# A change to a kernel

A Trainium2 kernel in raw Bass. Each change is traced through the code before it is run; then its result is given, and at the end why.

## The inputs

From the reference program:

~~~python
D_MODEL = 1024
BATCH = 1
SEQ = 512
DEPTH = 2
ATTN_HEADS = 8
ATTN_HEAD_DIM = 64
ATTN_WIDTH = ATTN_HEADS * ATTN_HEAD_DIM
IDX_HEADS = 4
IDX_HEAD_DIM = 64
MAX_TOPK = 256
Q_BLOCK = 128
HGRN_HEADS = 4
HGRN_KEY_DIM = 128
HGRN_VAL_DIM = 128
HGRN_F_WIDTH = HGRN_HEADS * HGRN_KEY_DIM
HGRN_WIDTH = HGRN_HEADS * HGRN_VAL_DIM
HGRN_CHUNK = 64
D_FF = -(-8 * D_MODEL // (3 * 256)) * 256
ROPE_THETA = 10000.0
EPS = 1e-6
IN_WIDTHS = (ATTN_WIDTH, ATTN_WIDTH, ATTN_WIDTH,
             IDX_HEADS * IDX_HEAD_DIM, IDX_HEAD_DIM, IDX_HEADS,
             HGRN_F_WIDTH, HGRN_F_WIDTH, HGRN_WIDTH, HGRN_WIDTH,
             D_MODEL, D_MODEL)
D_IN = sum(IN_WIDTHS)
DEPTH_2 = 1
N_META = 16
GRID_W = 64
HEAD_DIM = 64
A_HEADS = 8
A_KV_HEADS = 2
A_GROUP = A_HEADS // A_KV_HEADS
A_WIDTH = A_HEADS * HEAD_DIM
A_KV_WIDTH = A_KV_HEADS * HEAD_DIM
B_HEADS = 4
B_VDIM = 2 * HEAD_DIM
B_WIDTH = B_HEADS * B_VDIM
MIX_WIDTH = A_WIDTH + B_WIDTH
_drawn_inputs = setup_inputs
def setup_inputs(seed=0):
    out = dict(first_inputs(seed))
    for name, value in second_inputs(seed + 1).items():
        if name != "x":
            out[name + "_2"] = value
    return out
def setup_inputs(seed=0):
    import zlib
    import numpy as np
    out = dict(_drawn_inputs(seed))
    spreads = {}
    factors = {'norm_mix': 4.128,
     'norm_ffn': 3.59,
     'q_norm': 8.0,
     'k_norm': 8.0,
     'hgrn_norm': 8.0,
     'hgrn_lower_bound': 4.838,
     'a_q_norm_g_2': 8.0,
     'a_k_norm_g_2': 8.0,
     'b_lambda_q2_2': 21.706,
     'b_lambda_k2_2': 64.0,
     'meta_tokens_2': 3.763,
     'b_q_norm_g_2': 8.0,
     'b_k_norm_g_2': 8.0,
     'b_lambda_q1_2': 5.399,
     'b_lambda_k1_2': 8.0,
     'b_subln_g_2': 8.0,
     'ffn_norm_g_2': 8.0}
    for name, (base, spread) in spreads.items():
        noise = np.random.default_rng([zlib.crc32(name.encode()), seed]).standard_normal(out[name].shape)
        drawn = base * np.exp(spread * noise) if base else spread * noise
        out[name] = __import__('jax').numpy.asarray(drawn.astype(out[name].dtype))
    for name, factor in factors.items():
        out[name] = (out[name] * factor).astype(out[name].dtype)
    return out
~~~

## The kernel

This version passes the check below. Parts that the changes do not touch are left out, as marked.

~~~python
from contextlib import ExitStack
import numpy as np
import concourse.bass as bass
from concourse import mybir
F32 = mybir.dt.float32
F32R = mybir.dt.float32r
I32 = mybir.dt.int32
ACT = mybir.ActivationFunctionType
ALU = mybir.AluOpType
AX = mybir.AxisListType
P = 128
D = 1024
T = 512
KT = D // P
# ... lines 15 to 22 left out
AH, AD = 8, 64
IH = 4
HH = 4
# ... lines 26 to 32 stand in the diff
BOFF = [0, 128, 384, 768]
BIG = 2.0 ** 63
C_ONES, C_IDENT, C_BLOCK, C_CAUSAL = (P * i for i in range(4))
# ... lines 36 to 42 left out
META = 16
TM = T + META
L2 = LAYERS
GRID = 64
# ... lines 47 to 53 left out
HALVES = (slice(0, HALF), slice(HALF, T))
# ... lines 55 to 67 left out
def weight_plan():
    chunks, tiles, ready, midway = [], [], {}, [0]
    def tile(name, bank, chunk_end=True):
# ... lines 71 to 73 left out
    def first_mixer(l):
        for i, n in enumerate(("ik", "iq0", "iq1", "q0", "q1", "q2", "q3", "k0", "k1", "k2", "k3")):
# ... lines 76 to 129 left out
    bank = dict(tiles)
    seq, before, last, used = {}, {}, {}, [0] * NB
    for n, b in tiles:
        before[n], last[b] = last.get(b), n
        seq[n] = used[b]
        used[b] += not counted_apart(n[1])
# ... lines 136 to 142 stand in the diff
PAIRS_A = 4
STEPS = TB * UNITS
# ... lines 145 to 157 left out
def program(nc, wst, xin, pos, cst, vec, cst2, meta, gates, out):
    chunks, index, ready, bankof, seq, before = weight_plan()
    ctx = ExitStack()
    with ctx:
# ... lines 162 to 176 left out
        WK = 107.25
# ... lines 178 to 182 left out
        iqk = sbt("iqk", WK + 48, 3, T)
# ... lines 184 to 236 left out
        ang, kk, rr, rc = (sbt(f"ang{i}", WK + 2 + 2 * i, T) for i in range(4))
        ps = ctx.enter_context(nc.psum_tensor("ps", [P, 8 * 512], F32))
# ... lines 239 to 245 stand in the diff
            return ps[:, at:at + TM]
        ones, ident, block, causal = (kc[:, P * i:P * i + P] for i in range(4))
        inv = kc[:, C_INV:C_INV + 1]
        eps = small[:, 127:128]
        def sem(name):
            return ctx.enter_context(nc.semaphore(name))
# ... lines 252 to 258 left out
        in_dma = sem("in_dma")
        pos_dma = sem("pos_dma")
        x_dma = [[sem(f"x_dma{half}{i}") for i in range(4)] for half in range(2)]
        cst_dma = sem("cst_dma")
# ... lines 263 to 268 stand in the diff
        sum_done = sem("sum_done")
        ms_done = sem("ms_done")
# ... lines 271 to 275 left out
        sin_ready = sem("sin_ready")
# ... lines 277 to 281 left out
        is_ready = sem("is_ready")
        relu_ready = sem("relu_ready")
        relu_used = sem("relu_used")
# ... lines 285 to 368 left out
        def taken(eng, name):
            l, n = name
            if n.startswith(("wo", "dn")):
                kind, i = n[:2], int(n[2])
                if i in tail(l, kind) and n[-1] != "b":
                    eng.wait_ge(x_half, l + 1)
                else:
                    eng.wait_ge(x_new, 8 * (2 * l + (kind == "dn")) + i + 1)
            elif n.startswith("ph"):
                eng.wait_ge(stage_used, 8 * l + int(n[2:]) + 1)
            elif n[0] == "g" and n[1].isdigit():
                eng.wait_ge(gs_ready, FT * l + int(n[1:]) + 1)
            elif n.startswith("u"):
                eng.wait_ge(act_ready, FT * l + int(n[1:]) + 1)
            else:
                eng.wait_ge(acc_free[bankof[name]], seq[name] + 1)
# ... lines 385 to 394 left out
        def _(eng):
# ... lines 396 to 408 left out
            eng.dma_start(kc[:, P:C_W], cst[:, P:C_W]).then_inc(cst_dma, 16)
# ... lines 410 to 424 left out
        def _(eng):
            rounds = len(chunks) // WSLOTS
            def split(c, s, landed):
                eng.wait_ge(w_dma[s], landed)
                eng.sem_inc(w_seen, 1)
                for i, part in enumerate((slice(0, 512), slice(512, 1024))):
# ... lines 431 to 433 left out
                    eng.tensor_tensor(w_lo[s][:, part], w_raw[s][:, part], w_hi[s][:, part].bitcast(F32), ALU.subtract)\
# ... lines 435 to 460 left out
            for n in range(2, 2 * L2 + 1, 2):
                ahead = index[(n // 2, "ik" if n < 2 * L2 else "qa0")] + 4
# ... lines 463 to 471 left out
        def _(eng):
            step, after = chain(eng, astep)
            eng.dma_start(kc[:, 0:P], cst[:, 0:P]).then_inc(in_dma, 16)
            eng.dma_start(vecs[:, :], vec).then_inc(in_dma, 16)
            eng.preload_act_table_set(LN_EXP)
# ... lines 477 to 490 stand in the diff
            def free(ins, name):
                ins.then_inc(acc_free[bankof[name]], 1)
            def square(n, j, half=None):
# ... lines 494 to 500 left out
                cols = slice(0, T) if half is None else HALVES[half]
# ... lines 502 to 505 left out
            def norm(n):
                squares(n)
                eng.preload_act_table_set(LN_EXP)
# ... lines 509 to 517 left out
            def first_norm():
                behind = {5: (0, 1), 6: (2, 3), 7: (4, 5, 6, 7)}
                first_squares(0, range(KT))
                for half, cols in enumerate(HALVES):
                    r = bank(6 + half, 0, HALF)
                    eng.wait_ge(ms_done, half + 1)
                    after(step(eng.activation(r, r, ACT.Ln, scale=1.0 / D, bias=eps)))
                    eng.activation(r, r, ACT.Exp, scale=-0.5).then_inc(rstd_ready, 1)
# ... lines 526 to 530 left out
            def normalise(n):
                square(n, 7, 0)
                for half, cols in enumerate(HALVES):
                    eng.wait_ge(ms_done, rstd_before(n) + half + 1)
                    after(step(eng.activation(rstd[:, cols], bank(6 + half, 0, HALF), ACT.Ln, scale=1.0 / D, bias=eps)))
                    eng.activation(rstd[:, cols], rstd[:, cols], ACT.Exp, scale=-0.5).then_inc(rstd_ready, 1)
# ... lines 537 to 548 left out
            def norm_behind(n):
# ... lines 550 to 561 left out
                eng.preload_act_table_set(LN_EXP)
                eng.wait_ge(ms_done, rstd_before(n) + 1)
                after(step(eng.activation(rstd[:, :], bank(6), ACT.Ln, scale=1.0 / D, bias=eps)))
                after(step(eng.activation(rstd[:, :], rstd[:, :], ACT.Exp, scale=-0.5)))
# ... lines 566 to 580 left out
            def head_norm_2(r):
# ... lines 582 to 585 left out
                after(step(eng.activation(rrs2[r % 2][:, 0:w], bank(6 + r % 2, 0, w), ACT.Ln, scale=1.0 / AD, bias=eps)))
                eng.activation(rrs2[r % 2][:, 0:w], rrs2[r % 2][:, 0:w], ACT.Exp, scale=-0.5).then_inc(rrs_ready, 1)
            for l in range(LAYERS):
                if l:
                    norm(2 * l)
# ... lines 591 to 596 stand in the diff
                        iw_rows = slice(AD, AD + IH)
                        eng.activation(iwt[iw_rows, :], a[iw_rows, :], ACT.Copy, scale=1.0 / 16).then_inc(iw_ready, 1)
                    free(eng.activation(raw[r % TURNS][:, :], a, ACT.Copy), (l, n))
                    taken(eng, (l, n))
# ... lines 601 to 607 stand in the diff
                def qk_copy(i):
                    r = i + 3
                    n = (l, f"q{i}" if i < 4 else f"k{i - 4}")
                    a = acc(n)
                    if r >= TURNS:
                        eng.wait_ge(rope_done, 11 * l + r - TURNS + 1)
                    free(eng.activation(raw[r % TURNS][:, :], a, ACT.Copy), n)
                    taken(eng, n)
                    exchange(11 * l + r, raw[r % TURNS])
                def qk_square(i):
                    r = i + 3
                    taken(eng, (l, f"q{i}" if i < 4 else f"k{i - 4}"))
# ... lines 620 to 622 left out
                def qk_norm(i):
                    eng.wait_ge(rms_ready, 8 * l + i + 1)
# ... lines 625 to 636 stand in the diff
                    qk_square(i)
                    if i:
# ... lines 639 to 647 left out
                def exps(p, lo, hi):
                    eng.wait_ge(negm_ready, 4 * l + p + 1)
                    for n in range(lo, hi):
                        b, i = n // 2, n % 2
                        x = p_sb[i][:, b, 0:NKEYS[b]]
                        eng.activation(x, x, ACT.Exp, scale=AD ** -0.5, bias=small[:, 8 + n:9 + n],
                                       accum_out=small[:, 32 + n:33 + n]).then_inc(p_exp, 1)
                def turned(p):
                    for b in range(TB):
# ... lines 657 to 659 left out
                        eng.activation(pt_sb[0][:, 0:b + 1, b * P:(b + 1) * P],
                                       bank(TURN_BANKS[b % 2][0], 0, NKEYS[b]).rearrange("p (k q) -> p k q", q=P),
# ... lines 662 to 680 left out
                eng.activation(xf[0], fl, ACT.Exp, scale=-1.0).then_inc(prep_a, 1)
                taken(eng, (l, "hg2"))
                taken(eng, (l, "hg3"))
                eng.wait_ge(prep_v, 2 * l + 1)
                if l:
                    for h in range(HH):
                        k = step(eng.activation(b_sb[:, h, :], xl[0][:, h, :], ACT.Ln,
                                                scale=lbv[3][:, h:h + 1], bias=small[:, 126:127]))
                eng.activation(xf[1], xf[0], ACT.Ln, bias=small[:, 126:127]).then_inc(prep_a, 1)
# ... lines 690 to 693 left out
                eng.activation(fl, fl, ACT.Exp, scale=-1.0).then_inc(prep_a, 1)
# ... lines 695 to 698 left out
                eng.preload_act_table_set(LN_EXP)
                def gate(i):
# ... lines 701 to 705 left out
                    taken(eng, (l, f"gate{i}"))
                    eng.dma_start(gates[g], gt[i % 2][:, :]).then_inc(gate_out[i % 2], 16)
                bl = b_sb[:, :, :].rearrange("p a b -> p (a b)")
                def decay(j):
                    eng.wait_ge(lvd, 9 * l + j)
                    if j <= LEVELS:
# ... lines 712 to 714 left out
                        step(eng.activation(xa, xa, ACT.Exp))
                        eng.activation(xb, bb, ACT.Exp).then_inc(lve, 1)
                    elif j == 8:
                        eng.wait_ge(lv_mm, 8 * l + 7)
                        eng.activation(xf[0], bl, ACT.Exp).then_inc(lve, 1)
                        totals = b_sb[:, :, :].rearrange("p h (n t) -> p (h n) t", t=P)[:, :, P - 1]
                        eng.activation(small[:, 96:112], totals, ACT.Exp).then_inc(et_ready, 1)
                    else:
                        eng.activation(xf[1], xf[1], ACT.Exp).then_inc(lve, 1)
# ... lines 724 to 736 left out
                for h in range(HH):
# ... lines 738 to 756 left out
                    k = step(eng.activation(ors[:, :], bank(6 + h % 2), ACT.Ln, scale=1.0 / P, bias=eps))
                    after(k)
                    eng.activation(ors[:, :], ors[:, :], ACT.Exp, scale=-0.5).then_inc(ors_ready, 1)
                split_y(6)
                split_y(7)
                def fetch(i):
# ... lines 763 to 765 left out
                    elif i == 0:
# ... lines 767 to 784 left out
                        fetch(i + 2)
                if l == LAYERS - 1:
# ... lines 787 to 792 stand in the diff
            eng.wait_ge(mm_ms, 1)
            after(step(eng.activation(small[:, 96:112], bank(7, 0, META), ACT.Ln, scale=1.0 / D, bias=eps)))
            eng.activation(small[:, 96:112], small[:, 96:112], ACT.Exp, scale=-0.5).then_inc(mm_rs, 1)
            eng.wait_ge(lam_sum, 1)
            eng.activation(small[:, 50:52], bank(7, 64, 2), ACT.Exp).then_inc(lam_exp, 1)
            squares(2 * L2)
            eng.preload_act_table_set(LN_EXP)
            normalise(2 * L2)
            eng.dma_start(kc2[:, :], cst2).then_inc(in2_dma, 16)
            for r in range(len(R2_NAMES)):
# ... lines 803 to 814 left out
                taken(eng, n)
# ... lines 816 to 826 left out
            taken(eng, (L2, "vam"))
# ... lines 828 to 834 left out
            def exps(t):
# ... lines 836 to 838 left out
                for i in range(2):
                    s, col = 2 * t + i, 8 * (u % 2) + 2 * b + i
                    eng.wait_ge(nm2_ready, s + 1)
                    eng.activation(pe[u % 2][:, 2 * b + i, :], score_tile(u, i), ACT.Exp,
# ... lines 843 to 854 left out
            def turned_meta(u):
                rows = 2 * META if u < PAIRS_A else META
                eng.wait_ge(tm_ready, u + 1)
                eng.activation(ptm[0:rows, :], bank(6)[0:rows, :], ACT.Copy).then_inc(tm_taken, 1)
# ... lines 859 to 876 left out
            def result_norm(h):
                eng.wait_ge(oms2_ready, h + 1)
                after(step(eng.activation(ors2[:, :], bank(6), ACT.Ln, scale=1.0 / P, bias=eps)))
                eng.activation(ors2[:, :], ors2[:, :], ACT.Exp, scale=-0.5).then_inc(ors2_ready, 1)
# ... lines 881 to 905 left out
        def _(eng):
# ... lines 907 to 910 left out
            eng.wait_ge(in_dma, 32)
            lbv = [small[:, 64 + 4 * i:68 + 4 * i] for i in range(8)]
# ... lines 913 to 915 left out
            def norm(n, between={}):
                g = V_NORM + 8 * n
                for half, cols in enumerate(HALVES):
                    eng.wait_ge(rstd_ready, rstd_before(n) + half + 1)
                    done = tiles_before(n) + 8 * half
                    for j in range(KT + 1):
# ... lines 922 to 926 left out
                        if j:
                            i = j - 1
                            eng.wait_ge(hi_ready, done + i + 1)
                            eng.tensor_tensor(h_lo[:, i, cols], htb[i % 2][:, cols], h_hi[:, i, cols].bitcast(F32),
                                              ALU.subtract).then_inc(h_ready, 1)
# ... lines 932 to 940 left out
                       .then_inc(first_sum, 1)
            def first_norm():
# ... lines 943 to 948 stand in the diff
                            if j >= 2:
                                eng.wait_ge(h_ready, 8 * half + j - 1)
                            eng.scalar_tensor_tensor(bank(4 + j % 2, 0, HALF), x_sb[:, j, cols], vecs[:, j:j + 1],
                                                     bank(6 + half, 0, HALF), ALU.mult, ALU.mult).then_inc(ht_ready, 1)
                        if j:
                            i = j - 1
                            eng.wait_ge(hi_ready, 8 * half + i + 1)
                            eng.tensor_tensor(h_lo[:, i, cols], bank(4 + i % 2, 0, HALF), h_hi[:, i, cols].bitcast(F32),
                                              ALU.subtract).then_inc(h_ready, 1)
                        if half == 0 and j in behind:
                            first_sums(1, behind[j])
            def scaled_rest(n, j):
                g = V_NORM + 8 * n + j
                eng.wait_ge(hi_ready, tiles_before(n) + j + 1)
                eng.scalar_tensor_tensor(h_lo[:, j, :], x_sb[:, j, :], vecs[:, g:g + 1], h_hi[:, j, :].bitcast(F32),
                                         ALU.mult, ALU.subtract).then_inc(h_ready, 1)
            def angles():
                eng.wait_ge(pos_dma, 16)
                after(step(eng.tensor_copy(ang[:, :], posi[:, :])))
                after(step(eng.tensor_scalar(ang[:, :], ang[:, :], inv, None, ALU.mult)))
                magic = 1.5 * 2.0 ** 23
                after(step(eng.tensor_scalar(kk[:, :], ang[:, :], float(1 / (2 * np.pi)), magic, ALU.mult, ALU.add)))
                after(step(eng.tensor_scalar(kk[:, :], kk[:, :], magic, None, ALU.subtract)))
            def reduced_angles():
                c1 = 6.28125
                c2 = float(np.floor((2 * np.pi - c1) * 2 ** 17) / 2 ** 17)
                c3 = float(2 * np.pi - c1 - c2)
# ... lines 976 to 988 stand in the diff
                after(step(eng.tensor_tensor(lbv[2], lbv[2], lbv[4], ALU.mult)))
                after(step(eng.tensor_tensor(lbv[3], lbv[1], lbv[2], ALU.add)))
# ... lines 991 to 1006 stand in the diff
                if j >= 2:
                    eng.wait_ge(sum_done, done + j - 1)
# ... lines 1009 to 1036 left out
            def ffn(l):
                chunk0 = index[(l, "g0")]
                eng.wait_ge(rstd_ready, rstd_before(2 * l + 1) + 1)
                def tile(r, s):
# ... lines 1041 to 1051 left out
                    eng.tensor_tensor(a_lo[:, i, :].rearrange("p o t -> p (o t)"), ft[s][:, :],
                                      a_hi[:, i, :].rearrange("p o t -> p (o t)").bitcast(F32), ALU.subtract)\
# ... lines 1054 to 1057 left out
            def meta_norm():
# ... lines 1059 to 1067 left out
                eng.tensor_tensor(hm_lo[:, :, :], sqm[:, :, :], hm_hi[:, :, :].bitcast(F32), ALU.subtract)\
                   .then_inc(hm_ready, 1)
                eng.wait_ge(lam_exp, 1)
                after(step(eng.tensor_tensor(small[:, 52:53], small[:, 50:51], small[:, 51:52], ALU.subtract)))
                after(step(eng.tensor_scalar(small[:, 52:53], small[:, 52:53], -1.0, -LAM_INIT, ALU.mult, ALU.add)))
                after(step(eng.tensor_scalar(small[:, 53:54], vecs[:, V_SUB:V_SUB + 1], 1.0 - LAM_INIT, None, ALU.mult)))
            def rope_2(r):
                n = R2_NAMES[r]
                taken(eng, (L2, n))
# ... lines 1077 to 1101 left out
                elif n[0] == "k":
# ... lines 1103 to 1138 left out
            def result_lower(u):
                eng.wait_ge(ysp_hi, 8 * L2 + u + 1)
                y = kept[u][:, :] if u < KEPT else bank(7) if u < PAIRS_A else osb2[:, :]
                eng.tensor_tensor(h_lo[:, u, :], y, h_hi[:, u, :].bitcast(F32), ALU.subtract).then_inc(ysp_lo, 1)
# ... lines 1143 to 1146 left out
            for l in range(LAYERS):
                if l:
                    step(eng.tensor_copy(bias_t[:, 0:P], causal))
# ... lines 1150 to 1158 stand in the diff
                    i = r - 3
                    dst = iqk[:, r, :] if r < 3 else q_sb[:, i, :] if i < 4 else k_sb[:, i - 4, :]
                    name = (l, ("ik", "iq0", "iq1")[r] if r < 3 else f"q{i}" if i < 4 else f"k{i - 4}")
                    taken(eng, name)
# ... lines 1163 to 1180 left out
                    if r < 3:
                        rows = slice(0, AD if r == 0 else P)
                        eng.tensor_tensor(dst[rows, :], rope_cos[rows, :], rt2[rows, :], ALU.add).then_inc(rope_done, 1)
# ... lines 1184 to 1193 left out
                for u in range(12):
                    b, h = 1 + u // 4, u % 4
                    nk = NKEYS[b]
                    w = small[:, 16 + 4 * b + h:17 + 4 * b + h]
                    eng.wait_ge(relu_ready, 12 * l + u + 1)
                    if h == 0:
                        ins = eng.tensor_scalar(score[:, b - 1, 0:nk], relu_tile(u, nk), w, None, ALU.mult)
                    else:
                        eng.wait_ge(relu_used, 12 * l + u)
                        ins = eng.scalar_tensor_tensor(score[:, b - 1, 0:nk], relu_tile(u, nk), w,
                                                       score[:, b - 1, 0:nk], ALU.mult, ALU.add)
                    ins.then_inc(relu_used, 1)
                eng.wait_ge(relu_used, 12 * (l + 1))
# ... lines 1207 to 1210 left out
                for i in range(8):
                    for _ in range(2):
                        for b in (1, 2, 3):
                            after(last[b])
                            last[b] = step(eng.max(m8[b], score[:, b - 1, 0:NKEYS[b]]))
                        for b in (1, 2, 3):
                            after(last[b])
                            s = score[:, b - 1, 0:NKEYS[b]]
                            last[b] = step(eng.match_replace(s, m8[b], s, MARK))
                    rope(3 + i)
                for b in (1, 2, 3):
                    after(last[b])
                    k = step(eng.tensor_scalar(bias_t[:, BOFF[b]:BOFF[b] + NKEYS[b]], score[:, b - 1, 0:NKEYS[b]],
                                               -2.0e38, NEG, ALU.is_gt, ALU.mult))
                after(k)
                for p in range(PAIRS_1):
                    if p:
                        eng.wait_ge(t_ready[0], 16 * l + 4 * p)
                    for n in range(8):
                        b, i = n // 2, n % 2
                        nk = NKEYS[b]
                        eng.wait_ge(s_ready, 32 * l + 8 * p + n + 1)
                        eng.tensor_tensor_reduce(p_sb[i][:, b, 0:nk], bank(SCORE_BANKS[b % 2][i], 0, nk),
                                                 bias_t[:, BOFF[b]:BOFF[b] + nk], 1.0, MARK,
# ... lines 1235 to 1239 left out
                    for n in range(8):
                        b, i = n // 2, n % 2
                        x = p_sb[i][:, b, 0:NKEYS[b]]
                        eng.tensor_scalar(x, x, small[:, 40 + n:41 + n], None, ALU.mult).then_inc(p_norm, 1)
                    for b in range(TB):
# ... lines 1245 to 1247 left out
                        eng.tensor_copy(pt_sb[1][:, 0:b + 1, b * P:(b + 1) * P],
                                        bank(TURN_BANKS[b % 2][1], 0, NKEYS[b]).rearrange("p (k q) -> p k q", q=P)).then_inc(t_taken[1], 1)
# ... lines 1250 to 1259 left out
                if l:
                    for h in range(HH):
                        k = step(eng.scalar_tensor_tensor(b_sb[:, h, :], f_sb[:, h, :], lbv[6][:, h:h + 1],
                                                          b_sb[:, h, :], ALU.subtract, ALU.max, reverse0=True))
                    after(k)
                    k = step(eng.tensor_tensor(bf, bf, xf[1], ALU.subtract))
# ... lines 1266 to 1273 left out
                def exponent(j):
# ... lines 1275 to 1285 left out
                    if j <= LEVELS:
# ... lines 1287 to 1289 left out
                        eng.tensor_tensor(halves(x, j)[0], whole, ba, ALU.subtract).then_inc(lvd, 1)
                    elif j == 9:
# ... lines 1292 to 1294 left out
                        eng.tensor_tensor(x.rearrange("p (n t) -> p n t", t=P), tot, b3, ALU.subtract)\
# ... lines 1296 to 1308 left out
                if l:
                    for h in range(HH):
                        k = step(eng.tensor_scalar(f_sb[:, h, :], f_sb[:, h, :], lbv[5][:, h:h + 1], None, ALU.mult))
# ... lines 1312 to 1343 left out
                def lower_y(i):
                    eng.wait_ge(ysp_hi, 8 * l + i + 1)
                    src = ya[:, i, :] if i < 4 else yh[:, i - 4, :]
                    eng.tensor_tensor(h_lo[:, i, :], src, h_hi[:, i, :].bitcast(F32), ALU.subtract).then_inc(ysp_lo, 1)
# ... lines 1348 to 1359 left out
                for i in range(KT):
# ... lines 1361 to 1366 left out
                    taken(eng, (l, f"pa{i}"))
                    taken(eng, (l, f"ph{i}"))
                    eng.tensor_tensor(mt[i % 2][:, :], mt1[:, :], mt2[:, :], ALU.add).then_inc(m_ready, 1)
                    eng.wait_ge(m_top, 8 * l + i + 1)
# ... lines 1371 to 1376 stand in the diff
                add_residual(2 * l + 1, l, "dn")
            norm(2 * L2, second_half(L2 - 1))
# ... lines 1379 to 1404 left out
        def _(eng):
            def begin(name):
                if before[name] is not None:
                    taken(eng, before[name])
# ... lines 1409 to 1419 left out
            def chunk(name):
                c = index[name]
                eng.wait_ge(w_ready, 2 * c + 2)
                return c
            def half_chunk(name):
                c = index[name]
                eng.wait_ge(w_ready, 2 * c + 1)
                return c
            def gemm(name, x_h=h_hi, x_l=h_lo):
                c = half_chunk(name)
                o = begin(name)
                for k in range(KT):
                    if k == KT // 2:
                        chunk(name)
                    m = product(o, *weights(c, k), x_h[:, k, :], x_l[:, k, :], k == 0, k == KT - 1)
                m.then_inc(w_used, 1)
            def gemm_first(names, n):
                cs = [chunk(x) for x in names]
                os = [begin(x) for x in names]
                for half, cols in enumerate(HALVES):
                    for k in range(KT):
# ... lines 1441 to 1443 left out
                        for c, o in zip(cs, os):
                            m = product(o[:, cols], *weights(c, k), h_hi[:, k, cols], h_lo[:, k, cols],
# ... lines 1446 to 1474 stand in the diff
                    for t in range(TB):
                        o = begin((l, f"{n}{t}")) if c4 == 0 else bank(t)
                        for j in range(2):
                            if t == 0 and j == 1:
                                chunk((l, f"{n}{c4}"))
                            k = 2 * c4 + j
                            toks = slice(t * P, (t + 1) * P)
# ... lines 1482 to 1485 left out
                        elif c4 == 3:
# ... lines 1487 to 1489 left out
            def mean_square(n, half=None):
                cols = slice(0, T) if half is None else HALVES[half]
# ... lines 1492 to 1495 left out
                eng.matmul(o, ones, ssum[:, cols], start=True, stop=False)
                eng.wait_ge(sq_ready, squares_before(n) + KT + (1 if half else 0))
                eng.matmul(o, ones, sqb[1][:, cols], start=False, stop=True).then_inc(ms_done, 1)
            def meta_sums():
                eng.wait_ge(mm_sq, 1)
                for j in range(KT):
                    m = eng.matmul(bank(7, 0, META), ones, sqm[:, j, :], start=j == 0, stop=j == KT - 1)
                m.then_inc(mm_ms, 1)
            def lam_sums():
                eng.wait_ge(mm_rs, 1)
                eng.wait_ge(lam_in, 1)
                eng.matmul(bank(7, 64, 2), ones, small[:, 48:50], start=True, stop=True).then_inc(lam_sum, 1)
# ... lines 1508 to 1521 left out
            def ffn(l):
                cs = [chunk((l, n)) for n in ("g0", "u0")]
# ... lines 1524 to 1532 left out
                for n in ("g1", "u1"):
                    gemm((l, n))
# ... lines 1535 to 1537 left out
                for i in range(2 + (FT - 2) // 6 * 6, FT):
                    gemm((l, f"g{i}"))
                    gemm((l, f"u{i}"))
                for n in range(KT - len(tail(l, "dn"))):
                    o = begin((l, f"dn{n}"))
                    for k in range(FT):
                        i = n * FT + k
                        if i % 8 == 0:
                            c = half_chunk((l, f"dn{i // 8}"))
                        elif i % 8 == 4:
                            chunk((l, f"dn{i // 8}"))
# ... lines 1549 to 1553 left out
                        elif k == FT - 1:
# ... lines 1555 to 1559 left out
                for n in tail(l, "dn"):
                    for half, cols in enumerate(HALVES):
                        o = begin((l, f"dn{n}" + ("b" if half else "")))[:, 0:HALF]
                        for k in range(FT):
                            i = n * FT + k
                            c = index[(l, f"dn{i // 8}")] if half else chunk((l, f"dn{i // 8}"))
# ... lines 1566 to 1568 left out
                            if half and i % 8 == 7:
                                m.then_inc(w_used, 1)
                        if not half:
# ... lines 1572 to 1586 stand in the diff
                    if i >= 2:
                        eng.wait_ge(rrs_ready, 8 * l + i - 1)
                    eng.matmul(bank(6 + i % 2), block, rsq[i % 2][:, :], start=True, stop=True).then_inc(rms_ready, 1)
                gemm((l, "q1"))
                eng.wait_ge(iw_ready, l + 1)
                if l == 0:
                    eng.wait_ge(cst_dma, 16)
                rows = slice(AD, AD + IH)
                for t in range(TB):
                    m = eng.transpose(bank(6, IH * t, IH), iwt[rows, t * P:(t + 1) * P], ident[rows, rows])
                m.then_inc(iwt_ready, 1)
                gemm((l, "q2"))
                eng.wait_ge(iwt_ready, 2 * l + 2)
                eng.wait_ge(rope_done, 11 * l + 3)
# ... lines 1601 to 1621 stand in the diff
                    for n in range(8):
                        b, i = n // 2, n % 2
# ... lines 1624 to 1628 left out
                        elif i == 0 and b == 0:
                            for x in ("f3", "v2", "v3"):
                                taken(eng, (l, x))
                        rows = slice(64 * i, 64 * i + 64)
                        eng.matmul(bank(SCORE_BANKS[b % 2][i], 0, NKEYS[b]), q_sb[rows, p, b * P:(b + 1) * P],
                                   k_sb[rows, p, 0:NKEYS[b]], start=True, stop=True).then_inc(s_ready, 1)
                for i in range(4):
                    gemm((l, f"f{i}"))
                eng.wait_ge(rope_done, 11 * (l + 1))
                eng.wait_ge(rrs_ready, 8 * (l + 1))
                def values(p):
# ... lines 1640 to 1643 left out
                    for kb in range(TB):
                        for i in range(2):
                            h, rows = 2 * p + i, slice(64 * i, 64 * i + 64)
                            m = eng.matmul(ps[rows, 512 * 6 + kb * P:512 * 7], v_sb[:, kb, h * AD:(h + 1) * AD],
                                           pt_sb[i][:, kb, kb * P:T], start=kb == 0, stop=kb == TB - 1)
                    m.then_inc(y_ready, 1)
                def transposes(p):
                    for n in range(8):
# ... lines 1652 to 1655 left out
                        elif p and b == 0:
# ... lines 1657 to 1660 left out
                def fill(i):
                    gemm((l, f"hq{i}" if i < 4 else f"hg{i - 4}"))
# ... lines 1663 to 1676 left out
                def level(i):
                    if i == 0:
                        eng.wait_ge(keys_ready, l + 1)
                        eng.wait_ge(hq_ready, l + 1)
                        taken(eng, (l, "hv2"))
                        taken(eng, (l, "hv3"))
# ... lines 1683 to 1688 left out
                    for n in range(16):
                        h, cols = n // TB, slice(n % TB * P, n % TB * P + P)
# ... lines 1691 to 1700 left out
                def gate_step(i):
                    for g in GATE_STEPS[i]:
                        gemm((l, f"gate{g}"))
# ... lines 1704 to 1707 left out
                def o_square(h):
                    eng.wait_ge(osq_ready, 4 * l + h + 1)
                    eng.matmul(bank(6 + h % 2), ones, osq[:, :], start=True, stop=True).then_inc(oms_ready, 1)
# ... lines 1711 to 1737 left out
                def projected(i, half):
                    c = chunk((l, f"pr{i}"))
# ... lines 1740 to 1754 left out
                cs = [chunk((l, f"wo{i}")) for i in range(2)]
# ... lines 1756 to 1762 left out
                for i in range(2, KT):
                    gemm((l, f"wo{i}"), m_hi, m_lo)
# ... lines 1765 to 1780 left out
            for i in range(4):
                gemm((L2, f"qb{i}"))
                for r in ((0, 1), (2, 3), (4,), (5,))[i]:
                    head_sums_2(r)
            for i, n in enumerate(R2_NAMES[8:13]):
                name = (L2, n)
                c, o = chunk(name), begin(name)
# ... lines 1788 to 1795 left out
            c, o = chunk(name), begin(name)
            for t in range(TB):
# ... lines 1798 to 1802 left out
                elif t == 2:
# ... lines 1804 to 1814 left out
            def values_in(n, ks):
# ... lines 1816 to 1819 left out
                toks = slice(n * P, (n + 1) * P)
                o, xh, xl_ = (bank(6 if n else 4), h_hi[:, :, toks], h_lo[:, :, toks]) if n < TB else \
                    (bank(6)[0:META, :], hm_hi, hm_lo)
                for k in ks:
                    c = (half_chunk, chunk)[k % 2]((L2, f"vb{k // 2}"))
# ... lines 1825 to 1830 left out
            def scores_2(t):
# ... lines 1832 to 1837 left out
                for part in (slice(0, T), slice(T, TM)):
                    for i in range(2):
                        rows = slice(64 * i, 64 * i + 64)
# ... lines 1841 to 1877 left out
            def values(u, j):
# ... lines 1879 to 1892 left out
                rows = [slice(64 * i, 64 * i + 64) for i in range(2)]
# ... lines 1894 to 1911 left out
            def o_square_2(h):
                eng.wait_ge(osq2_ready, h + 1)
                eng.matmul(bank(6), ones, osq2[:, :], start=True, stop=True).then_inc(oms2_ready, 1)
# ... lines 1915 to 1949 left out
A_ORDER = np.arange(AH * AD).reshape(2, 4, AD).transpose(1, 0, 2).reshape(-1)
def weight_stream(w_in, w_pa, w_ph, w_out, w_ffn_in, w_ffn_out, w_in_2, w_out_2, w_gate_2, w_up_2, w_down_2):
# ... lines 1952 to 1955 left out
    for c, (l, name) in enumerate(chunks):
# ... lines 1957 to 1962 left out
        elif kind in ("q", "k", "iq"):
# ... lines 1964 to 1966 left out
        elif kind in ("v", "hv", "vb"):
            out[c] = tiles_of(w[2 * P * n:2 * P * (n + 1)], slice(off[kind], off[kind] + 512))
        elif kind in off:
# ... lines 1970 to 1973 left out
        elif kind == "wo":
            rows = np.concatenate([A_ORDER, np.arange(512, 1024)]) if l == L2 else np.arange(1024)
# ... lines 1976 to 2004 left out
def constants_2():
# ... lines 2006 to 2010 left out
    rows, cols = np.floor(t / GRID).astype(np.float32), (np.arange(T) % GRID).astype(np.float32)
# ... lines 2012 to 2060 left out
~~~

## The check

Each version is built for the chip and then run in the instruction-level simulator with its race detector on. The run must end, and the outputs must be finite and agree with the reference within bounds. A version can fail by a data race, a semaphore race, a deadlock, NaN or inf, wrong values, a read of memory that it has not written, or a refusal by the build. The simulator fills memory that was never written with NaN and refuses most reads of bytes that still belong to an earlier tile. The race detector takes semaphore waits and drains, with what follows from them, as order. Queue order serves between TensorE's matmuls and transposes, except in the row-tile case below; on another engine it does not order a compute instruction's write after an earlier compute instruction's read, whatever the distance. It also counts as data races, when nothing orders them, two engines on one PSUM bank and 32-partition quadrant, reads included; two matmuls from different row tiles of one tiling mode into one bank and quadrant; and two Pool instructions in which different Q7 cores both read or both write the same 16 partitions, the cores being counted from each operand's start partition. A wait on an engine's compute instruction covers its earlier compute instructions. Most reads of SBUF or PSUM bytes last written under another tensor's name are refused, padding included.

## Change 1, to the kernel above

~~~diff
--- before.py
+++ after.py
@@ -26,7 +26,7 @@
 WSLOTS = 6
 TURNS = 6
 NB = 8
-WARM = 12
+SINES = "trig_and_small"
 LN_EXP = "natural_log_exp_and_others"
 LEVELS = 7
 NKEYS = [P * (b + 1) for b in range(TB)]
@@ -136,7 +136,8 @@
     index = {n: i for i, n in enumerate(chunks)}
     return chunks, index, ready, bank, seq, before
 PAIRS_1 = AH // 2
-RELU_BANKS = (6, 7, 4)
+RELU_BANKS = (4, 3, 6, 7)
+BEHIND_PAIR = {1: (0, 1), 2: (2, 3), 3: (4, 5), 4: (6,), 5: (7,)}
 SCORE_BANKS = ((3, 7), (1, 2))
 TURN_BANKS = ((1, 2), (4, 5))
 UNITS = 8
@@ -239,7 +240,7 @@
         def bank(b, lo=0, n=512):
             return ps[:, 512 * b + lo:512 * b + lo + n]
         def relu_tile(u, nk):
-            return bank(RELU_BANKS[u % 3], 0, nk)
+            return bank(RELU_BANKS[u % 4], 0, nk)
         rope_cos, rope_sin = bank(4), bank(5)
         def score_tile(u, i):
             at = 0 if i == 0 else 1024 - META + 512 if u < PAIRS_A else 1024
@@ -263,6 +264,7 @@
         first_sq = sem("first_sq")
         first_sum = sem("first_sum")
         tab_done = sem("tab_done")
+        lb_done = sem("lb_done")
         x_new = sem("x_new")
         x_half = sem("x_half")
         sq_ready = sem("sq_ready")
@@ -477,14 +479,15 @@
             lbv = [small[:, 64 + 4 * i:68 + 4 * i] for i in range(8)]
             def tables():
                 eng.wait_ge(tab_done, 1)
-                eng.activation(lbv[1], lbv[1], ACT.Exp).then_inc(tab_done, 1)
-                eng.activation(lbv[2], lbv[2], ACT.Exp).then_inc(tab_done, 1)
-                eng.wait_ge(tab_done, 4)
-                eng.activation(lbv[6], lbv[6], ACT.Ln).then_inc(tab_done, 1)
-                eng.wait_ge(tab_done, 6)
                 eng.activation(sin_t[:, :], rr[:, :], ACT.Sin).then_inc(tab_done, 1)
                 eng.activation(cos_t[:, :], rc[:, :], ACT.Sin).then_inc(tab_done, 1)
                 eng.preload_act_table_set(LN_EXP)
+            def lower_bounds():
+                eng.wait_ge(lb_done, 1)
+                eng.activation(lbv[1], lbv[1], ACT.Exp).then_inc(lb_done, 1)
+                eng.activation(lbv[2], lbv[2], ACT.Exp).then_inc(lb_done, 1)
+                eng.wait_ge(lb_done, 4)
+                eng.activation(lbv[6], lbv[6], ACT.Ln).then_inc(lb_done, 1)
             def acc(name):
                 eng.wait_ge(*complete(name))
                 return bank(bankof[name])
@@ -591,6 +594,7 @@
                     eng.activation(rope_sin, sin_t[:, :], ACT.Copy).then_inc(sin_ready, 1)
                 else:
                     first_norm()
+                    eng.preload_act_table_set(SINES)
                 for r, n in enumerate(("ik", "iq0", "iq1")):
                     a = acc((l, n))
                     if r == 0:
@@ -601,7 +605,6 @@
                     exchange(11 * l + r, raw[r % TURNS])
                 if l == 0:
                     tables()
-                    eng.wait_ge(tab_done, 8)
                     eng.activation(rope_sin, sin_t[:, :], ACT.Copy).then_inc(sin_ready, 1)
                 eng.wait_ge(rope_done, 11 * l + 1)
                 eng.dma_start(iqk[AD:P, 0, :], iqk[0:AD, 0, :]).then_inc(ik_dma, 16)
@@ -625,12 +628,13 @@
                     dst = q_sb[:, i, :] if i < 4 else k_sb[:, i - 4, :]
                     after(step(eng.activation(dst, bank(6 + i % 2), ACT.Ln, scale=1.0 / AD, bias=eps)))
                     eng.activation(dst, dst, ACT.Exp, scale=-0.5).then_inc(rrs_ready, 1)
+                for i in range(2):
+                    qk_copy(i)
                 for u in range(12):
                     nk = NKEYS[1 + u // 4]
                     eng.wait_ge(is_ready, 12 * l + u + 1)
                     eng.activation(relu_tile(u, nk), relu_tile(u, nk), ACT.Relu).then_inc(relu_ready, 1)
-                for i in range(3):
-                    qk_copy(i)
+                qk_copy(2)
                 for i in range(8):
                     if i + 3 < 8:
                         qk_copy(i + 3)
@@ -787,6 +791,8 @@
                     eng.wait_ge(yh_ready, 4 * LAYERS)
                     eng.dma_start(xm[:, :, :], meta.rearrange("p (k t) -> p k t", k=KT)).then_inc(in2_dma, 16)
                 norm_behind(2 * l + 1)
+                if l == 0:
+                    lower_bounds()
                 ffn(l)
             eng.wait_ge(in2_dma, 16)
             eng.activation(sqm[:, :, :], xm[:, :, :], ACT.Square).then_inc(mm_sq, 1)
@@ -943,6 +949,9 @@
                 behind = {7: (1,), 8: (2, 3, 4, 5, 6)}
                 first_sums(0, range(1, KT))
                 for half, cols in enumerate(HALVES):
+                    if half:
+                        eng.wait_ge(cst_dma, 16)
+                        angles()
                     eng.wait_ge(rstd_ready, half + 1)
                     for j in range(KT + 1):
                         if j < KT:
@@ -976,13 +985,13 @@
                 for j, c in enumerate((c1, c2, c3)):
                     after(step(eng.scalar_tensor_tensor(rr[:, :], kk[:, :], -c, rr[:, :] if j else ang[:, :],
                                                         ALU.mult, ALU.add)))
-            def tables():
+            def lower_bounds():
                 lbv = [small[:, 64 + 4 * i:68 + 4 * i] for i in range(8)]
                 b0, b1 = vecs[:, V_LB:V_LB + 4], vecs[:, V_LB + 4:V_LB + 8]
                 after(step(eng.tensor_tensor(lbv[0], b0, b1, ALU.max)))
                 after(step(eng.tensor_tensor(lbv[1], b0, lbv[0], ALU.subtract)))
-                eng.tensor_tensor(lbv[2], b1, lbv[0], ALU.subtract).then_inc(tab_done, 1)
-                eng.wait_ge(tab_done, 3)
+                eng.tensor_tensor(lbv[2], b1, lbv[0], ALU.subtract).then_inc(lb_done, 1)
+                eng.wait_ge(lb_done, 3)
                 after(step(eng.tensor_tensor(lbv[3], lbv[1], lbv[2], ALU.add)))
                 after(step(eng.reciprocal(lbv[4], lbv[3])))
                 after(step(eng.tensor_tensor(lbv[1], lbv[1], lbv[4], ALU.mult)))
@@ -991,16 +1000,17 @@
                 after(step(eng.tensor_tensor(lbv[3], lbv[3], lbv[1], ALU.subtract)))
                 after(step(eng.tensor_scalar(lbv[5], lbv[3], -1.0, 1.0, ALU.mult, ALU.add)))
                 after(step(eng.tensor_scalar(lbv[7], lbv[3], 0.0, NEG, ALU.is_le, ALU.mult)))
-                eng.tensor_scalar(lbv[6], lbv[3], 2.0 ** -60, None, ALU.max).then_inc(tab_done, 1)
-                eng.wait_ge(tab_done, 5)
+                eng.tensor_scalar(lbv[6], lbv[3], 2.0 ** -60, None, ALU.max).then_inc(lb_done, 1)
+                eng.wait_ge(lb_done, 5)
                 after(step(eng.tensor_tensor(lbv[6], lbv[6], lbv[7], ALU.add)))
+            def tables():
                 after(step(eng.tensor_scalar(rr[:, :], rr[:, :], float(np.pi), float(-np.pi), ALU.min, ALU.max)))
                 after(step(eng.tensor_scalar(rc[:, :], rr[:, :], float(np.pi / 2), None, ALU.add)))
                 after(step(eng.tensor_scalar(rr[:, :], rr[:, :], kc[:, C_SIGN:C_SIGN + 1], None, ALU.mult)))
                 after(step(eng.tensor_scalar(kk[:, :], rc[:, :], float(np.pi), float(-2 * np.pi), ALU.is_gt, ALU.mult)))
                 after(step(eng.tensor_tensor(rc[:, :], rc[:, :], kk[:, :], ALU.add)))
                 eng.tensor_scalar(rc[:, :], rc[:, :], float(np.pi), float(-np.pi), ALU.min, ALU.max).then_inc(tab_done, 1)
-                eng.wait_ge(tab_done, 8)
+                eng.wait_ge(tab_done, 3)
             def add_square(n, j):
                 done = sums_before(n)
                 eng.wait_ge(sq_ready, squares_before(n) + j + 1)
@@ -1150,9 +1160,7 @@
                     norm(2 * l, second_half(l - 1))
                 else:
                     first_norm()
-                    eng.wait_ge(cst_dma, 16)
                     step(eng.tensor_copy(bias_t[:, 0:P], causal))
-                    angles()
                     reduced_angles()
                     tables()
                 def rope(r):
@@ -1371,6 +1379,8 @@
                     eng.tensor_tensor(m_lo[:, i, :], mt[i % 2][:, :], m_hi[:, i, :].bitcast(F32), ALU.subtract)\
                        .then_inc(m_split, 1)
                 add_residual(2 * l, l, "wo")
+                if l == 0:
+                    lower_bounds()
                 ffn(l)
                 if l == LAYERS - 1:
                     meta_norm()
@@ -1446,29 +1456,36 @@
                                         k == 0, k == KT - 1)
                             if half and k == KT - 1:
                                 m.then_inc(w_used, 1)
-            def gemm_start(a, b):
-                names = (a, b)
+            def keep_busy(n, w):
+                for i in range(n):
+                    eng.matmul(bank(7, 0, w), ones, ones[:, 0:w], start=True, stop=True)
+            def gemm_start(names):
+                eng.wait_ge(in_dma, 32)
+                keep_busy(12, P)
                 eng.wait_ge(first_sum, KT - 1)
                 eng.matmul(bank(6, 0, HALF), ones, sq0[0][:, 0, :], start=True, stop=True).then_inc(ms_done, 1)
+                keep_busy(5, P)
                 for half, cols in enumerate(HALVES):
                     steps = [(n, k) for n in names for k in range(KT)] if half == 0 else \
                         [(n, k) for k in range(KT) for n in names]
                     for n, k in steps:
                         if half == 0 and k == 0:
-                            half_chunk(n)
-                        elif half == 0 and k == KT // 2:
-                            chunk(n)
-                            if n == b:
+                            if n == names[2]:
                                 eng.wait_ge(first_sq, 2 * KT)
                                 eng.matmul(bank(7, 0, HALF), ones, sq0[1][:, 1, :], start=True, stop=False)
                                 eng.wait_ge(first_sum, 2 * KT - 3)
                                 eng.matmul(bank(7, 0, HALF), ones, sq0[1][:, 0, :], start=False, stop=True)\
                                    .then_inc(ms_done, 1)
+                            half_chunk(n)
+                        elif half == 0 and k == KT // 2:
+                            chunk(n)
                         eng.wait_ge(h_ready, 8 * half + k + 1)
                         m = product(bank(bankof[n])[:, cols], *weights(index[n], k), h_hi[:, k, cols], h_lo[:, k, cols],
                                     k == 0, k == KT - 1)
                         if half and k == KT - 1:
                             m.then_inc(w_used, 1)
+                        if half == 0 and n == names[0]:
+                            keep_busy(1, 64)
             def gemm_tokens(l, n, then=None):
                 for c4 in range(4):
                     c = half_chunk((l, f"{n}{c4}"))
@@ -1572,15 +1589,10 @@
                             m.then_inc(acc_ready, 1)
             for l in range(LAYERS):
                 if l == 0:
-                    eng.wait_ge(in_dma, 32)
-                    for i in range(WARM):
-                        eng.matmul(bank(7, 0, P), ones, ones, start=True, stop=True)
-                    gemm_start((l, "ik"), (l, "iq0"))
-                    for n in ("iq1", "q0"):
-                        gemm((l, n))
+                    gemm_start([(l, n) for n in ("ik", "iq0", "iq1")])
                 else:
                     gemm_first([(l, n) for n in ("ik", "iq0", "iq1")], 2 * l)
-                    gemm((l, "q0"))
+                gemm((l, "q0"))
                 def head_sums(r):
                     i = r - 3
                     eng.wait_ge(rsq_ready, 8 * l + i + 1)
@@ -1601,21 +1613,24 @@
                 eng.wait_ge(ik_dma, 16 * (l + 1))
                 c = chunk((l, "q3"))
                 q3 = begin((l, "q3"))
-                for u in range(12):
-                    b, h = 1 + u // 4, u % 4
-                    rows = slice(64 * (h % 2), 64 * (h % 2) + 64)
-                    if u >= 3:
-                        eng.wait_ge(relu_used, 12 * l + u - 2)
-                    eng.matmul(relu_tile(u, NKEYS[b]), iqk[rows, 1 + h // 2, b * P:(b + 1) * P],
-                               iqk[rows, 0, 0:NKEYS[b]], start=True, stop=True).then_inc(is_ready, 1)
-                    if u in range(2, 2 + KT):
-                        k = u - 2
+                taken(eng, (l, "q0"))
+                for j in range(6):
+                    if j >= 2:
+                        eng.wait_ge(relu_used, 12 * l + 2 * j - 2)
+                    for u in (2 * j, 2 * j + 1):
+                        b, h = 1 + u // 4, u % 4
+                        rows = slice(64 * (h % 2), 64 * (h % 2) + 64)
+                        eng.matmul(relu_tile(u, NKEYS[b]), iqk[rows, 1 + h // 2, b * P:(b + 1) * P],
+                                   iqk[rows, 0, 0:NKEYS[b]], start=True, stop=True).then_inc(is_ready, 1)
+                    for k in BEHIND_PAIR.get(j, ()):
                         m = product(q3, *weights(c, k), h_hi[:, k, :], h_lo[:, k, :], k == 0, k == KT - 1)
                         if k == KT - 1:
                             m.then_inc(w_used, 1)
-                eng.wait_ge(relu_used, 12 * (l + 1))
+                eng.wait_ge(relu_used, 12 * l + 10)
                 for i in range(4):
                     gemm((l, f"k{i}"))
+                    if i == 0:
+                        eng.wait_ge(relu_used, 12 * (l + 1))
                     head_sums(3 + i)
                 gemm_tokens(l, "v", lambda c4: head_sums(7 + c4))
                 def scores(p):
~~~

### Trace

1. The diff, in its order.
   - Constants: `WARM` goes, `SINES` arrives. `RELU_BANKS` becomes (4, 3, 6, 7), taken by `u % 4`. `BEHIND_PAIR` and the semaphore `lb_done` are new.
   - ScalarE: `tables()` keeps only the two Sin activations. `lower_bounds()` takes the Exp/Ln work and moves to layer 0, before `ffn`. A preload of `SINES` follows `first_norm()`, and `eng.wait_ge(tab_done, 8)` before the `rope_sin` copy is deleted. `qk_copy(0)` and `qk_copy(1)` move ahead of the Relu loop.
   - VectorE: `cst_dma` and `angles()` move between the halves of `first_norm`. `lower_bounds` is split off, and the final `tab_done` wait becomes 3.
   - TensorE: `keep_busy` is new, and `gemm_start` takes three names. Indexer scores go in pairs with `taken(eng, (l, "q0"))`, a wait for 10, and later a wait for 12.

2. Does `lb_done` count correctly? VectorE raises it to 1 after `lbv[2]`. ScalarE waits for 1, and its two Exps bring 2 and 3. VectorE waits for 3, and its max gives 4. ScalarE waits for 4, and the Ln gives 5. VectorE waits for 5. Each wait has one set of increments, so the handshake closes. The layer-0 uses of `lbv` printed on both engines stand under `if l`, so the results are first needed in layer 1, after `ffn(0)`.

3. Does `tab_done` count correctly? VectorE's last clamp of `rc` gives 1. ScalarE waits for 1, and the Sins give 2 and 3. VectorE waits for 3. No other printed increment remains, so there is no hang, and VectorE sees both tables complete.

4. Pair loop, buffers. j=0 uses u=0 in bank 4 and u=1 in bank 3. j=1 uses banks 6 and 7. j=2 waits for `relu_used` 12l+2, then reuses banks 4 and 3 of u=0 and 1. j=3 waits for 12l+4 and reuses the banks of u=2 and 3. j=5 waits for 12l+8, then u=10 and 11 reuse the banks of u=6 and 7. Every tile has been read before it is rewritten. Even u uses rows 0–63 in banks 4 and 6, and odd u uses rows 64–127 in banks 3 and 7, so no bank receives both row tiles. `BEHIND_PAIR` gives k = 0,1 / 2,3 / 4,5 / 6 / 7, all eight once, with `w_used` at k=7.

5. What else owns bank 3? The bank numbers in `weight_plan` are left out. The added `taken(eng, (l, "q0"))` waits until q0's accumulator has been taken, and ScalarE now performs `qk_copy(0)` before its first Relu wait, so no cycle arises. `qk_copy(1)` needs q1, which TensorE issues before the pair loop. Both have r below `TURNS`, so no rope wait is met. After the loop the wait for 12l+10 covers u=9, the last user of bank 3. The wait for 12(l+1) comes before `head_sums(3)` and the later `head_sums` calls, which reach banks 6 and 7, last used by u=10 and 11. Closed as far as printed.

6. `bank(4)` is also `rope_cos`. Is it overwritten early? TensorE waits for `rope_done` 11l+3 before the scores, so the first three ropes have ended. Bank 4 was in the old triple as well.

7. `gemm_start` and bank 7. The 12 and 5 `keep_busy` products and the 64-column ones after each ik step all go to bank 7, in half 0 only. The half-1 mean-square group opens in bank 7 at `names[2]`, after all of those in TensorE order, and with `start=True`. VectorE and ScalarE touch bank 7 only after `ms_done` 2. The group waits for `first_sq` 16 and `first_sum` 13. VectorE makes its `first_sums(1, ...)` at j=7 and 8 of half 0, which need the half-0 `hi_ready` but not the iq1 products. No cycle. At the last k the `w_used` increments come in the order ik, iq0, iq1.

8. VectorE `angles()` in the middle of `first_norm`. `inv` lies in `kc` beyond column P, loaded under `cst_dma`, and the wait for 16 stands before it. `causal` is read later and is covered by the same wait. `ang` and `kk` start at WK+2 KiB and above. What overlaps them in half 1 stands in omitted lines, so nothing is concluded there.

9. ScalarE activation sets. Copy is in every set by the Trainium skill (ScalarE: Activation LUTs), so the first three copies run under `SINES`. That page does not list the name "trig_and_small", which gives no ground for a refusal. `tables()` reloads `LN_EXP` after its Sins.

10. The deleted wait. ScalarE now issues `eng.activation(sin_t[:, :], rr[:, :], ACT.Sin).then_inc(tab_done, 1)`, the cosine Sin, the preload, and then `eng.activation(rope_sin, sin_t[:, :], ACT.Copy)`. What orders the Copy's read after the first Sin's write? The only wait in that stretch, `tab_done` ≥ 1, is met by VectorE before either Sin. The old wait for 8 required both Sin increments. Its counterpart would be 3, and only VectorE has that wait, in its own stream. No `after(...)` joins the accesses.

11. Could distance or the table load replace it? The Trainium skill (VectorE: DVE Perf Modes) says that the post-operation drain does not make a same-engine read-after-write safe. It reports stale ScalarE operands, though it also says that one intervening DVE operation removed the measured staleness. That is a timing observation, not a semaphore order. This code waits even at distance: the `max`/`match_replace` chains over b = 1, 2, 3 call `after(last[b])`, with other blocks' operations in between. The old code kept its wait behind the same cosine and the same preload. The ScalarE page mentions drain time with a table load, but the printed lines issue no explicit drain. If the preload counted as one, the order would exist, and that leaves real doubt.

12. `lower_bounds` in layer 0. VectorE enters after `add_residual(2 * l, l, "wo")`, ScalarE after `norm_behind(1)`. The printed part of `norm_behind` needs `ms_done`, which comes from sums made during the residual. No printed dependence on VectorE's later `ffn` is visible.

13. Weighing. Bank rotation, semaphore counts and the three-name start close on the printed waits. The one open access is `rope_sin` reading `sin_t` on ScalarE after its own unawaited write, met on every schedule in layer 0. The forecast is a data race on `sin_t`, with the preload's possible drain as the main way it could still pass.

Verdict before the run: it fails with a data race (chance of passing: 36 in 100).

### Result

The version failed with a data race.

~~~text
RaceCondition: Single-core race (core 0)
READ(sin_t_71) without proper synchronization with prior op WRITE(sin_t_71) which is Activation instruction #49, but this READ is only synchronized with Activation instructions through #46.
Prior Instruction I-1059 : ACT Activation wait:S[tab_done]>=1 out=[dt.float32@sin_t_71_set:[[512, 128], [1, 512]]] in=[dt.float32@ang2_189_set:[[512, 128], [1, 512]], 0, 1, 0] func=ActivationFunctionType.Sin  update:S[tab_done]++1
Current Instruction I-1062 : ACT Activation out=[dt.float32@ps_set+2560:[[4096, 128], [1, 512]]] in=[dt.float32@sin_t_71_set:[[512, 128], [1, 512]], 0, 1, 0] func=ActivationFunctionType.Copy  update:S[sin_ready]++1
~~~

## Trying a fix

Steps 10 and 11 found this fault. `I-1059` is the Sin that writes `sin_t`, Activation instruction #49; `I-1062` is the Copy into `rope_sin`, ordered only through #46. The repair restores ScalarE's own wait, at the new count of 3.

~~~diff
--- before.py
+++ after.py
@@ -606,4 +606,5 @@
                 if l == 0:
                     tables()
+                    eng.wait_ge(tab_done, 3)
                     eng.activation(rope_sin, sin_t[:, :], ACT.Copy).then_inc(sin_ready, 1)
                 eng.wait_ge(rope_done, 11 * l + 1)
~~~

VectorE's clamp and the two Sins are the only printed increments of `tab_done`, so 3 means that both tables are written, and the Copy is then ordered after the Sin. All three increments precede the wait without needing the Copy, so no cycle arises. The remaining risk is a second fault that the early stop hid: the pair loop's bank 3, the moved `lower_bounds`, or an omitted line. The printed waits close there, which favours a pass. Chance of passing: 83 in 100.

The patched version passed the check.

The pass confirms that the added wait removes the reported race and that no later fault was hidden on the simulated schedule; the patched version was not run on a chip. The patch cures the fault. It takes back one deleted wait, with its count adapted, and also holds the Copy for the cosine Sin, whose output it does not read. The printed lines show no second place to mend.

## Why change 1 failed

The deciding rule comes from the message: issue order on ScalarE does not order a read after an earlier write. Before the change, `eng.wait_ge(tab_done, 8)` protected the Copy, because that count needed both Sin increments.

For the chip the matter is unclear. The Trainium skill (VectorE: DVE Perf Modes) reports stale ScalarE accumulator outputs used as the next `scale`, while one intervening DVE operation removed the staleness on VectorE. The ScalarE page gives a table switch a drain of about 1380 ns.

The trace in hindsight. The forecast was right. Step 10 decided it, by setting the deleted wait beside the single remaining `tab_done` wait and the read of `sin_t`. Step 11 left one doubt, "If the preload counted as one, the order would exist". The message settles that for the checker: the preload, issued between the two, gave no order. The chip side of the doubt stays open. Step 3's count of 3 agrees with the repaired wait. Steps 5, 8 and 12 rested partly on left-out lines: the bank numbers of `weight_plan`, the tensors overlapping `ang` in half 1, and part of `norm_behind`. The patched version keeps those parts unchanged, so the checker accepts them.

To carry over. When a change renumbers a semaphore after splitting a handshake, check that each engine that waited for the old final value is still ordered after its own earlier write, for example by a wait that counts that write, before it reads the output. An intervening activation and a table preload on ScalarE do not count as order for the checker.
